# A change to a kernel

A Trainium2 kernel in raw Bass. Each change is traced through the code before it is run; then its result is given, and at the end why.

## The inputs

From the reference program:

~~~python
D_MODEL = 2048
BATCH = 1
SEQ = 256
DEPTH = 1
N_META = 16
RWKV_HEAD = 64
RWKV_HEADS = D_MODEL // RWKV_HEAD
RWKV_DIM = RWKV_HEADS * RWKV_HEAD
DECAY_LORA = 96
ICL_LORA = 96
GATE_LORA = 256
DECAY_SCALE = math.exp(-0.5)
GN_EPS = 64e-5
POOL_WINDOWS = (2, 4, 8, 16)
POOL_GROUPS = len(POOL_WINDOWS)
POOL_DIM = D_MODEL // 2
POOL_GROUP_DIM = POOL_DIM // POOL_GROUPS
N_BRANCHES = 2
RWKV_SPLITS = (RWKV_DIM, RWKV_DIM, RWKV_DIM, DECAY_LORA, ICL_LORA, GATE_LORA)
RWKV_COLS = sum(RWKV_SPLITS)
IN_COLS = RWKV_COLS + POOL_DIM + N_BRANCHES * D_MODEL
PEER_HEADS = 8
PEER_TOPK = 16
N_KEYS = 128
N_EXPERTS = N_KEYS * N_KEYS
PEER_KEY_DIM = 256
PEER_HALF = PEER_KEY_DIM // 2
PEER_BLOCK = 128
DN_ALPHA = (2.0 * DEPTH) ** 0.25
DN_BETA = (8.0 * DEPTH) ** -0.25
LN_EPS = 1e-5
kernel_name = 'hybrid_rwkv7_pool_peer_deepnorm'
_drawn_inputs = setup_inputs
def setup_inputs(seed: int = 0) -> dict:
    key = jax.random.key(seed)
    ks = iter(jax.random.split(key, 40))
    nrm = lambda shape, scale: jax.random.normal(next(ks), shape, jnp.float32) * scale
    uni = lambda shape, lo, hi: jax.random.uniform(next(ks), shape, jnp.float32, lo, hi)
    L, D = DEPTH, D_MODEL
    return {
        'x': nrm((BATCH, SEQ, D), 1.0),
        'meta_tokens': nrm((N_META, D), 1.0),
        'ln_in_g': 1.0 + nrm((D,), 0.05),
        'ln_in_b': nrm((D,), 0.05),
        'w_in': nrm((L, D, IN_COLS), D ** -0.5),
        'mu_shift': uni((L, RWKV_COLS), 0.0, 1.0),
        'w0': uni((L, RWKV_DIM), -4.0, 2.0),
        'w_w2': nrm((L, DECAY_LORA, RWKV_DIM), DECAY_LORA ** -0.5),
        'a0': nrm((L, RWKV_DIM), 0.5),
        'w_a2': nrm((L, ICL_LORA, RWKV_DIM), ICL_LORA ** -0.5),
        'w_g2': nrm((L, GATE_LORA, RWKV_DIM), GATE_LORA ** -0.5),
        'k_k': 0.85 + nrm((L, RWKV_DIM), 0.05),
        'k_a': 1.0 + nrm((L, RWKV_DIM), 0.05),
        'r_k': nrm((L, RWKV_HEADS, RWKV_HEAD), 0.1),
        'gn_g': 1.0 + nrm((L, RWKV_DIM), 0.05),
        'gn_b': nrm((L, RWKV_DIM), 0.05),
        'w_pool': nrm((L, POOL_GROUPS, POOL_GROUP_DIM, POOL_GROUP_DIM), POOL_GROUP_DIM ** -0.5),
        'pool_scale': 1.0 + nrm((L, POOL_DIM), 0.1),
        'b_gate': nrm((L, N_BRANCHES, D), 0.1),
        'w_branch_a': nrm((L, RWKV_DIM, D), RWKV_DIM ** -0.5),
        'w_branch_b': nrm((L, POOL_DIM, D), POOL_DIM ** -0.5),
        'w_out': nrm((L, D, D), DN_BETA * D ** -0.5),
        'ln1_g': 1.0 + nrm((L, D), 0.05),
        'ln1_b': nrm((L, D), 0.05),
        'w_q_peer': nrm((L, D, PEER_HEADS * PEER_KEY_DIM), D ** -0.5),
        'sub_keys': nrm((L, 2, N_KEYS, PEER_HALF), PEER_HALF ** -0.5),
        'u_table': nrm((L, N_EXPERTS, D), D ** -0.5),
        'v_table': nrm((L, N_EXPERTS, D), DN_BETA),
        'ln2_g': 1.0 + nrm((L, D), 0.05),
        'ln2_b': nrm((L, D), 0.05),
    }
def setup_inputs(seed=0):
    import zlib
    import numpy as np
    out = dict(_drawn_inputs(seed))
    spreads = {}
    factors = {}
    for name, (base, spread) in spreads.items():
        noise = np.random.default_rng([zlib.crc32(name.encode()), seed]).standard_normal(out[name].shape)
        drawn = base * np.exp(spread * noise) if base else spread * noise
        out[name] = __import__('jax').numpy.asarray(drawn.astype(out[name].dtype))
    for name, factor in factors.items():
        out[name] = (out[name] * factor).astype(out[name].dtype)
    return out
~~~

## The kernel

This version passes the check below. Parts that the changes do not touch are left out, as marked.

~~~python
import concourse.bass as bass
from concourse import mybir
from contextlib import ExitStack
import numpy as np
F32 = mybir.dt.float32
I32 = mybir.dt.int32
U32 = mybir.dt.uint32
F32R = mybir.dt.float32r
ALU = mybir.AluOpType
ACT = mybir.ActivationFunctionType
AX = mybir.AxisListType
P = 128
D = 2048
KT = D // P
META = 16
SEQ = 256
T = META + SEQ
TT = SEQ // P
# ... lines 19 to 21 left out
NCH = 5
# ... lines 23 to 34 left out
HEADS = 8
TOPK = 16
# ... lines 37 to 39 left out
C_ID, C_IOTA, NKEPT = 0, 128, 144
# ... lines 41 to 44 left out
HALF = CH // 2
ROW_ALIGN = 512
def constants():
    both = np.zeros((P, NKEPT + NCONST), np.float32)
    kept, c = both[:, :NKEPT], both[:, NKEPT:]
# ... lines 50 to 71 left out
class Core:
    def __init__(self, nc, ctx):
        self.nc, self.ctx, self.sems = nc, ctx, []
    def sem(self, name, kept=False):
        s = self.nc.alloc_semaphore(name)
        if not kept:
            self.sems.append(s)
        return s
# ... lines 80 to 82 left out
    def sb(self, name, shape, dt=F32, ctx=None, side="left", align=32):
        return (ctx or self.ctx).enter_context(self.nc.sbuf_tensor(name, shape, dt, side=side, align_bytes=align))
    def ps(self, name, shape, ctx):
        return ctx.enter_context(self.nc.psum_tensor(name, shape, F32))
    def open_weights(self, w, ctx):
        half = [P, KT // 2, P]
        self.w_raw, self.w_high, self.w_rest = ([self.sb(f"{n}{i}", half, ctx=ctx) for i in range(3)] for n in ("w_half", "w_half_high", "w_half_rest"))
        self.s_raw = [self.sem(f"w_half{i}", kept=True) for i in range(3)]
        self.s_rounded, self.s_split, self.s_used = (self.sem(n, kept=True) for n in ("w_half_rounded", "w_half_split", "w_half_used"))
        W, A, B = (x.rearrange("(k p) c -> p k c", p=P) for x in (w["w_in"][0], w["w_branch_a"][0], w["w_branch_b"][0]))
# ... lines 93 to 98 left out
    def open_routing(self):
# ... lines 100 to 106 left out
        self.sc, self.sc2 = self.sb("scores", [P, TT, 2, N_KEYS]), self.sb("scores_left", [P, 2, N_KEYS])
        self.sv, self.si, self.sif = self.sb("side_best", [P, 2, TOPK]), self.sb("side_index", [P, 2, TOPK], U32), self.sb("side_index_f", [P, 2, TOPK])
        self.cand, self.cand2 = self.sb("candidates", [P, TOPK, TOPK]), self.sb("candidates_left", [P, TOPK * TOPK])
        self.tv, self.ti = self.sb("top", [P, TOPK]), self.sb("top_pos", [P, TOPK], U32)
        self.pij, self.pf = self.sb("top_side_pos", [P, 2, TOPK], U32), self.sb("top_side_pos_f", [P, 2, TOPK])
        self.hot = self.sb("one_hot", [P, 2, TOPK, TOPK])
        self.ef, self.ex = self.sb("expert_sides", [P, 2, TOPK]), self.sb("expert_f", [P, TOPK])
        self.s_s, self.s_scored, self.s_shift, self.s_exp, self.s_idx = (self.sem(f"route_{n}") for n in ("scores", "scored", "shift", "exp", "idx"))
# ... lines 115 to 120 stand in the diff
    def query_part(self, h, i, kt):
        return self.query_w[h % 3][2 * kt // KT][:, kt % (KT // 2), i * P:(i + 1) * P]
    def load_half(self, sp, g):
        src, h, c0 = self.halves[g]
        wait(sp, self.s_split, g - 2)
        sp.dma_start(self.w_raw[g % 3][:], src[:, h * KT // 2:(h + 1) * KT // 2, c0:c0 + P]).then_inc(self.s_raw[g % 3], 16)
    def round_half(self, act, g):
        wait(act, self.s_used, g - 2)
        act.wait_ge(self.s_raw[g % 3], 16 * (g // 3) + 16)
        self.nc.scalar.copy(self.w_high[g % 3][:].bitcast(F32R), self.w_raw[g % 3][:]).then_inc(self.s_rounded, 1)
    def rest_half(self, dve, g):
        dve.wait_ge(self.s_rounded, g + 1)
        rest_bits(self.nc.vector, self.w_rest[g % 3][:], self.w_raw[g % 3][:], self.w_high[g % 3][:]).then_inc(self.s_split, 1)
def wait(eng, sem, value):
    if not isinstance(value, int) or value > 0:
        eng.wait_ge(sem, value)
def leading_bits(nc, high, x):
    return nc.vector.tensor_copy(high.bitcast(F32R), x)
def rest_bits(eng, low, x, high):
    return eng.tensor_tensor(low.bitcast(F32R), x, high, ALU.subtract)
def split(nc, high, low, x):
# ... lines 142 to 144 left out
def product(nc, out, wts, x, start, stop):
    (wh, wl), (xh, xl) = wts, x
    for n, (a, b) in enumerate(((wh, xh), (wh, xl), (wl, xh))):
        mm = nc.tensor.matmul(out, a.bitcast(F32R), b.bitcast(F32R), start=start and n == 0, stop=stop and n == 2)
    return mm
def front_stage(k, w):
    nc = k.nc
    with ExitStack() as ctx:
        sb = lambda name, shape: k.sb(name, shape, ctx=ctx)
        lraw, lhigh, lrest = (sb(f"lora_weights{n}", [P, KT, POOL0 - LORA0]) for n in ("", "_high", "_rest"))
        turned = [sb(f"x_turned{i}", [P, KT, P]) for i in range(TT)]
        meta_turned = sb("meta_turned", [P, KT, META])
        raw, gb_raw, gb = sb("raw_vectors", [P, 2, P]), sb("ln_in_rows", [2 * KT, P]), sb("ln_in_vectors", [P, 2 * KT])
# ... lines 158 to 160 left out
        tp = [*k.project, k.ps("turn", [P, 512], ctx)]
        pv = k.ps("turn_vectors", [P, 512], ctx)
        pp = [k.ps(f"lora_project{i}", [P, T], ctx) for i in range(4)]
        s_meta, s_x = k.sem("in_meta"), [k.sem("in_x0"), k.sem("in_x1")]
        s_id, s_gb_raw, s_gb_turn, s_gb = k.sem("in_identity"), k.sem("in_ln_rows"), k.sem("in_ln_turned"), k.sem("in_ln_vectors")
        s_const, s_zero, s_raw, s_pv, s_om = (k.sem(f"in_{n}") for n in ("const", "zero", "raw", "vectors_turned", "one_minus_mu"))
        s_var, s_rstd, s_h = k.sem("in_var"), k.sem("in_rstd"), k.sem("in_h")
        s_turn, s_meta_ev, s_ev, s_hT = k.sem("in_turned"), k.sem("in_meta_evacuated"), k.sem("in_evacuated"), k.sem("in_hT")
        s_w, s_wround, s_wsplit = [k.sem(f"lora_w{g}") for g in range(4)], k.sem("lora_rounded"), k.sem("lora_split")
        s_mm, s_own, s_mix, s_wide = k.sem("lora_projected"), k.sem("lora_own"), k.sem("lora_mixed"), k.sem("in_gamma_beta")
        ident = k.kept[:, C_ID:C_ID + P]
# ... lines 172 to 174 left out
        QK, HK = KT // 4, KT // 2
        block = ctx.enter_context(nc.Block())
        @block.sync
        def _(sp):
            for t in range(TT):
                sp.dma_start(k.h[:, t, :], w["x"][0, t * P:(t + 1) * P, :]).then_inc(s_x[t], 16)
            src = w["w_in"][0].rearrange("(k p) c -> p k c", p=P)
            for g in range(4):
                sp.dma_start(lraw[:, QK * g:QK * g + QK, :], src[:, QK * g:QK * g + QK, LORA0:POOL0]).then_inc(s_w[g], 16)
            for g in range(3):
                k.load_half(sp, g)
            sp.dma_start(k.const[:], w["consts"][:, NKEPT:NKEPT + NCONST]).then_inc(s_const, 16)
            for n, (dst, g) in enumerate(((gam, "ln_in_g"), (bet, "ln_in_b"))):
                sp.wait_ge(s_hT, 2 + PIECES.index((n, 3)))
                sp.dma_start(dst, row_broadcast(w[g])).then_inc(s_wide, 16)
            for g in range(3, 6):
                k.load_half(sp, g)
            sp.wait_ge(s_const, 16)
        @block.gpsimd
        def _(pool):
            mu = w["mu_shift"][0, 0:3 * D].rearrange("(r c) -> r c", c=P)
            nc.gpsimd.memset(raw[:], 0.0).then_inc(s_zero, 1)
# ... lines 197 to 203 left out
            for r in rows:
                done = 0
                while done < r.shape[0]:
                    n = min(r.shape[0] - done, P - at % P)
                    pool.dma_start(raw[at % P:at % P + n, at // P, :], r[done:done + n, :]).then_inc(s_raw, 16)
# ... lines 209 to 213 left out
        def _(pe):
            pe.wait_ge(s_id, 16)
            pe.wait_ge(s_gb_raw, 32)
            nc.tensor.transpose(pv[:, 256:256 + 2 * KT], gb_raw[:], ident[0:2 * KT, 0:2 * KT]).then_inc(s_gb_turn, 1)
# ... lines 218 to 221 left out
            def turn(n):
# ... lines 223 to 226 left out
                if n > 2:
                    pe.wait_ge(s_ev, n - 2)
# ... lines 229 to 236 left out
            nc.tensor.transpose(pv[:, P:2 * P], raw[:, 1, :], ident).then_inc(s_pv, 1)
            def project(i, g):
# ... lines 239 to 243 left out
            def quarter_ready(g):
                pe.wait_ge(s_hT, 1 + TT * (g + 1))
# ... lines 246 to 253 left out
            for i in ORDER4:
# ... lines 255 to 258 left out
                mm.then_inc(s_mm, 1)
            for kt in range(KT):
                g, kh = divmod(kt, HK)
                if kh == 0:
                    pe.wait_ge(k.s_split, g + 1)
                mm = product(nc, k.project[0][:, 0:T], (k.w_high[g][:, kh, :], k.w_rest[g][:, kh, :]),
                             (k.hT_high[:, kt, :], k.hT[:, kt, :]), kt == 0, kt == KT - 1)
                if kh == HK - 1:
                    mm.then_inc(k.s_used, 1)
        @block.scalar
        def _(act):
            act.dma_start(xm, w["meta_tokens"]).then_inc(s_meta, 16)
            act.dma_start(k.kept[:], w["consts"][:, 0:NKEPT]).then_inc(s_id, 16)
# ... lines 272 to 279 left out
            nc.scalar.copy(gb[:], pv[:, 256:256 + 2 * KT]).then_inc(s_gb, 1)
            def round_lora(g):
                act.wait_ge(s_w[g], 16)
                nc.scalar.copy(lhigh[:, QK * g:QK * g + QK, :].bitcast(F32R), lraw[:, QK * g:QK * g + QK, :]).then_inc(s_wround, 1)
# ... lines 284 to 286 left out
            for n, (t, q) in enumerate(PIECES):
# ... lines 288 to 292 left out
                for j in range(4):
                    kt = 4 * q + j
                    ins = nc.scalar.activation(turned[t][:, kt, :], tp[(n + 1) % 3][:, j * P:(j + 1) * P], ACT.Identity,
# ... lines 296 to 319 left out
        def _(dve):
# ... lines 321 to 335 left out
            def rounded(n):
# ... lines 337 to 394 left out
            def residual(g, op, t):
                v.tensor_tensor(k.h[:, t, :], k.h[:, t, :], g, op)
# ... lines 397 to 448 left out
def rwkv_stage(k, w):
    nc = k.nc
    with ExitStack() as ctx:
        sb = lambda name, shape: k.sb(name, shape, ctx=ctx)
        two = lambda name, shape: [sb(f"{name}{i}", shape) for i in range(2)]
        three = lambda name, shape: [sb(f"{name}{i}", shape) for i in range(3)]
        HK = KT // 2
# ... lines 456 to 524 left out
        def _(pe):
            at, lead = [KT], [KT]
            def f(n, b, par):
                for _ in range(n):
# ... lines 529 to 531 left out
                    tile, kt = divmod(at[0], KT)
                    g, kh = divmod(at[0], HK)
# ... lines 534 to 744 left out
        def _(dve):
# ... lines 746 to 819 left out
            def Z(i, p, par):
                if i == 0:
# ... lines 822 to 826 left out
                    n.tensor_tensor(yb[:], yb[:], block_mask(C_M1 + HALF, NCH), ALU.add).then_inc(q["Y"], 1)
# ... lines 828 to 842 left out
            def T_(i, p, par):
                wait(dve, q["WT"], p * 5 + i)
                c0 = chunks(i).start
                if i in CARRIED:
                    both = inv[1][:, 0:TP].rearrange("p (c b t) -> p b c t", b=2, t=HALF)
                    n.tensor_tensor(yz[:], yz[:], both, ALU.add).then_inc(q["Y"], 1)
# ... lines 849 to 853 left out
                add = c3(inv[1][:, c0 * HALF:NCH * HALF], HALF)
                if i == LEVELS - 1:
                    wait(dve, q["Yfull"], p + 1)
                    y = ys[par][:, c0:, HALF:CH]
                    n.tensor_tensor(y, y, add, ALU.add).then_inc(q["Y"], 1)
                    return
                n.tensor_tensor(yb[:, c0:], yb[:, c0:], add, ALU.add).then_inc(q["Y"], 1)
# ... lines 861 to 866 left out
            def s_(c, p, par):
                if c < NCH - 1:
# ... lines 869 to 871 left out
                    if c:
                        ins = n.scalar_tensor_tensor(out=new, in0=s_ps, scalar=end, in1=spc[:], op0=ALU.mult, op1=ALU.add)
                    else:
                        ins = n.tensor_scalar(new, s_ps, end, None, ALU.mult)
                    ins.then_inc(q["S"], 1)
# ... lines 877 to 894 left out
            def gy(_, p, par):
# ... lines 896 to 898 left out
                rest_bits(n, k.ya_rest[:, p, :], yc[:], k.ya_high[:, p, :]).then_inc(q["done"], 1)
# ... lines 900 to 923 left out
def quarter(c):
    return slice(c * 512, (c + 1) * 512)
def row_broadcast(v):
    return v.rearrange("(a d) -> a d", a=1).to_broadcast((P, D))
def merge_stage(k, w):
    nc = k.nc
    groups = len(POOL_WINDOWS)
    with ExitStack() as ctx:
        HK = KT // 2
        parts = [(n, h) for n, kts in enumerate((KT, KT, KT, KT // 2)) for h in range(kts // HK)]
        PARTS = len(parts)
        gt = [k.sb(f"merge_gates{i}", [P, 2, SEQ], ctx=ctx) for i in range(2)]
        ps = [[k.project[n] if (i, n) in ((0, 0), (0, 1)) else k.ps(f"merge_ps{i}{n}", [P, 512], ctx) for n in range(4)] for i in range(2)]
        wm = k.pool_mix
        earlier = list(k.sems)
        s_wm, s_mix, s_window = [k.sem(f"pool_wm{g}") for g in range(groups)], k.sem("pool_mixed"), k.sem("pool_window")
        sums = [k.const[:, i * T:(i + 1) * T] for i in range(2)]
# ... lines 941 to 946 stand in the diff
            return ps[1][m // 2][:, m % 2 * SEQ:m % 2 * SEQ + SEQ]
        @block.sync
        def _(sp):
            for g in range(groups):
                sp.dma_start(wm[:, g, :, :], w["w_pool"][0, g].rearrange("(j p) d -> p j d", p=P)).then_inc(s_wm[g], 16)
            for g in range(first + GATES + 3, last):
# ... lines 953 to 959 stand in the diff
                hs = [j for j, (o, _) in enumerate(parts) if o == n]
                for j in hs:
                    g = first + m * PARTS + j
                    pe.wait_ge(k.s_split, g + 1)
                    for kh in range(HK):
                        kt = parts[j][1] * HK + kh
                        mm = product(nc, ps[m % 2][n][:, 0:SEQ], [x[g % 3][:, kh, :] for x in (k.w_high, k.w_rest)],
# ... lines 967 to 969 left out
                    mm.then_inc(k.s_used, 1)
# ... lines 971 to 981 left out
            for m in range(KT):
                wait(pe, s_done, m - 1)
                if m == 1:
                    pe.wait_ge(s_yb, 2 * groups)
                if m:
                    tile(m, 0, h)
                    tile(m, 1, h)
                tile(m, 2, (k.ya_high, k.ya_rest), None if m else mix)
# ... lines 990 to 995 stand in the diff
                for j, (n, h) in enumerate(parts):
                    g = first + m * PARTS + j
                    if first + GATES + 2 <= g + 3 < last:
                        k.round_half(act, g + 3)
                    if j == 0 and m:
                        act.wait_ge(s_sum, m)
                        nc.scalar.copy(k.mT_high[:, m - 1, :].bitcast(F32R), gt[(m - 1) % 2][:, 0, :]).then_inc(s_high, 1)
                    if n < 2 and h == 1:
                        wait(act, s_done, m - 1)
# ... lines 1005 to 1010 stand in the diff
                            nc.scalar.activation(k.ybT_high[:, y, :].bitcast(F32R), mixed(y), ACT.Copy,
                                                 scale=k.pool_scale[:, y:y + 1]).then_inc(s_yb_high, 1)
            act.wait_ge(s_sum, KT)
            nc.scalar.copy(k.mT_high[:, KT - 1, :].bitcast(F32R), gt[(KT - 1) % 2][:, 0, :]).then_inc(s_high, 1)
        @block.vector
        def _(dve):
            v = nc.vector
# ... lines 1018 to 1023 stand in the diff
                    g = first + m * PARTS + j
                    if first + GATES + 1 <= g + 3 < last:
                        k.rest_half(dve, g + 3)
                    if j == 0 and m:
                        keep(m - 1)
                    if m == 0 and j == 3:
                        for y in range(2 * groups):
# ... lines 1031 to 1040 stand in the diff
                        v.drain()
                        v.tensor_tensor(gt[m % 2][:, 0, :], gt[m % 2][:, 0, :], gt[m % 2][:, 1, :], ALU.add).then_inc(s_sum, 1)
            keep(KT - 1)
def residual(k, x, ps):
    return k.nc.vector.scalar_tensor_tensor(out=x, in0=x, scalar=ALPHA, in1=ps, op0=ALU.mult, op1=ALU.add)
def exps(k, act, h, t):
    act.wait_ge(k.s_shift, 2 * h + t + 1)
    k.nc.scalar.activation(k.gates[:, t, h, :], k.gates[:, t, h, :], ACT.Exp).then_inc(k.s_exp, 1)
# ... lines 1049 to 1062 left out
def route(k, dve, h, t):
# ... lines 1064 to 1074 left out
    v.tensor_tensor(k.gates[:, t, h, :], tv[:], tv[:, 0:1].to_broadcast((P, TOPK)), ALU.subtract).then_inc(k.s_shift, 1)
# ... lines 1076 to 1086 left out
    v.scalar_tensor_tensor(out=ex[:], in0=ef[:, 0], scalar=float(N_KEYS), in1=ef[:, 1], op0=ALU.mult, op1=ALU.add)
    d()
    v.tensor_copy(k.idx[:, t, h, :], ex[:]).then_inc(k.s_idx, 1)
def out_stage(k, w):
    nc = k.nc
    NB, QK = D // 512, KT // 4
# ... lines 1093 to 1102 stand in the diff
        s_pair_turn, s_pair, s_side_mm, s_side = (k.sem(n) for n in ("mean_std_turn", "mean_std", "side_mm", "side"))
        vec_raw, pair = k.cand2[0:2 * KT, 0:P], k.tv[:, 0:2]
# ... lines 1105 to 1121 stand in the diff
                        sp.dma_start(vec_raw[i * KT:(i + 1) * KT, :], w[name][0].rearrange("(r c) -> r c", c=P)).then_inc(s_key_in, 16)
                if g in (4, 5):
                    k.load_query(sp, w, 0, g - 4)
                if g in (7, 8):
                    dst, src = ((k.gam, "ln1_g"), (k.bet, "ln1_b"))[g - 7]
                    sp.dma_start(dst[:], row_broadcast(w[src][0])).then_inc(k.s_gb, 16)
                if g in (11, 13):
                    k.load_query(sp, w, 2, g // 2 - 5)
            for i in range(2):
                sp.wait_ge(s_split, QUARTERS - 1 + i)
                k.load_query(sp, w, 1, i)
        @block.tensor
# ... lines 1134 to 1140 stand in the diff
                    mm = part(n, q4, t, kh)
                return mm
            def turn(c):
                pe.wait_ge(s_ev, TT * c + 1)
                if c == 1:
# ... lines 1146 to 1151 left out
            def query(c):
                if c == 0:
                    pe.wait_ge(k.s_query_w[0], 32)
                for kt in range(4 * c, 4 * c + 4):
                    pe.wait_ge(s_tc, kt + 1)
                    for i in range(2):
# ... lines 1158 to 1168 stand in the diff
                for t in range(TT):
                    if q4 == 0 and n > 1:
                        pe.wait_ge(s_ev, TT * (n - 2) + t + 1)
                    mm = whole(n, q4, t)
                    if q4 == 3 and t == 0:
                        mm.then_inc(s_mm, 1)
                if q4 < 3:
                    mm.then_inc(s_used, 1)
# ... lines 1177 to 1182 stand in the diff
                    nc.tensor.transpose(tp[0][:, 2 * P:2 * P + 2 * KT], vec_raw, ident[0:2 * KT, 0:2 * KT]).then_inc(s_key_turn, 1)
                if n and q4 == 1:
                    turn(n - 1)
                if n and q4 == 3:
                    query(n - 1)
            last = NB - 1
            for q4 in range(4):
                pe.wait_ge(s_split, 4 * last + q4 + 1)
                if q4 == 0:
                    pe.wait_ge(s_ev, TT * (last - 2) + 1)
                mm = whole(last, q4, 0)
                if q4 == 1:
                    turn(last - 1)
            mm.then_inc(s_mm, 1)
            query(last - 1)
            turn(last)
            pe.wait_ge(s_ev, TT * (last - 2) + 2)
# ... lines 1200 to 1206 stand in the diff
                mm = nc.tensor.matmul(tp[0][0:2, i * P:(i + 1) * P], k.qT[i][:, GB], k.kT[:, i, :], start=True, stop=True)
            mm.then_inc(s_side_mm, 1)
            part(last, 0, 1, 2)
            pe.wait_ge(s_ev, TT * (last - 1) + 1)
            pe.wait_ge(s_pair, 1)
# ... lines 1212 to 1217 left out
            for q4 in range(1, 4):
                mm = whole(last, q4, 1)
            mm.then_inc(s_mm, 1)
        @block.scalar
        def _(act):
            def rounded(g):
                if g >= 4:
# ... lines 1225 to 1245 stand in the diff
                if g == 8:
                    act.wait_ge(s_key_turn, 1)
                    nc.scalar.copy(k.kT[:], tp[0][:, 0:2 * P].rearrange("p (s c) -> p s c", s=2)).then_inc(s_key, 1)
                    nc.scalar.copy(k.h1T[:, :, GB], tp[0][:, 2 * P:2 * P + 2 * KT].rearrange("p (c k) -> p k c", c=2)).then_inc(s_key, 1)
# ... lines 1250 to 1256 left out
            for i in range(2):
                nc.scalar.copy(k.qT[i][:, 0:P + 2], raw_query[i][:, 0:P + 2]).then_inc(s_q, 1)
            act.wait_ge(s_side_mm, 1)
            nc.scalar.copy(side, tp[0][0:2, 0:2 * P].rearrange("p (s c) -> p s c", s=2)).then_inc(s_side, 1)
            act.wait_ge(s_smm, 1)
            for i in range(2):
                ins = nc.scalar.activation(k.sc[:, 0, i, :], score[i], ACT.Copy, scale=k.rs[:, 0, 2:3])
            ins.then_inc(k.s_s, 1)
            exps(k, act, 0, 0)
        @block.vector
# ... lines 1267 to 1277 stand in the diff
                nc.vector.drain()
                nc.vector.bn_stats(k.stats[:, 0, NB - 1, :], x(NB - 1))
                norm_variance(nc, k.stats[:, 0], k.mv[:, 0], k.rs[:, 0]).then_inc(s_var, 1)
                nc.vector.tensor_scalar(pair[:, 0:1], k.mv[:, 0, 0:1], -1.0, None, ALU.mult)
                dve.wait_ge(s_rt, 1)
                norm_refine(nc, k.rs[:, 0])
                nc.vector.tensor_tensor(pair[:, 1:2], k.rs[:, 0, 0:1], k.rs[:, 0, 2:3], ALU.mult).then_inc(s_rstd, 1)
                dve.wait_ge(k.s_gb, 32)
# ... lines 1286 to 1300 stand in the diff
                    evacuate(n, t)
                nc.vector.drain()
                for t in range(TT):
                    nc.vector.bn_stats(k.stats[:, t, n, :], k.h[:, t, quarter(n)])
                for g in range(4 * n + 7, min(4 * n + 11, QUARTERS)):
# ... lines 1306 to 1308 left out
def route_peer_stage(k, w, out):
    nc = k.nc
    RU, RV, RD, UNIT = 6, 5, 8, 4
    AHEAD = 3
    TAIL = UNIT
    SLOTS = TT * HEADS * TOPK
    UNITS = SLOTS // UNIT
    PER_HEAD = TOPK // UNIT
    PER_TILE = UNITS // TT
    CLOSER = PER_TILE + 8
# ... lines 1319 to 1326 stand in the diff
        gam, bet, stats, mv, rs = k.gam, k.bet, k.stats, k.mv, k.rs
        y, rows = (k.third[:, i * KT // 2:(i + 1) * KT // 2, :].rearrange("p k c -> p (k c)") for i in range(2))
        pick = sb("row_of_two", [2, 2, P])
        acc0, late = k.bank[0:4], k.bank[4:8]
        acc, pq, pk = (acc0, late), late[0:2], late[2:4]
        s_tp, s_tc, s_h, s_h0 = k.sem("peer_turn"), k.sem("peer_turned"), k.sem("ln1_second"), k.sem("ln1_first")
        s_qmm, s_q, s_smm, s_s = k.sem("route_q_mm"), k.sem("route_q"), k.sem("route_s_mm"), k.s_s
        s_scored, s_idx, s_exp, s_gate = k.s_scored, k.s_idx, k.s_exp, k.sem("route_gate")
        s_var1, s_rt1 = k.sem("ln1_second_var"), k.sem("ln1_second_root")
        s_u = [k.sem(f"up_arrived{i}") for i in range(RU)]
        s_v = [k.sem(f"down_arrived{i}") for i in range(RV)]
        s_dot, s_gelu, s_weight, s_diag, s_added = k.sem("peer_dot"), k.sem("peer_gelu"), k.sem("peer_weight"), k.sem("peer_diag"), k.sem("peer_added")
        s_tail = k.sem("peer_tail")
        s_pick, s_row, s_wide = k.sem("row_pick"), k.sem("ln2_row"), k.sem("ln2_wide")
        WIDE_MM, WIDE_COPY = (PER_TILE - 8, PER_TILE - 4), (PER_TILE - 4, PER_TILE)
        s_aid, s_gb, s_var, s_root, s_norm, s_out = k.sem("peer_aid"), k.sem("ln2_rows"), k.sem("peer_var"), k.sem("peer_root"), k.sem("peer_norm"), k.sem("peer_out")
        ident = k.kept[:, C_ID:C_ID + P]
# ... lines 1344 to 1347 left out
        def last(t, c):
# ... lines 1349 to 1355 left out
        def _(sp):
            for h in range(3, HEADS):
                sp.wait_ge(s_qmm, 2 * (h - 3) + 2)
                for i in range(2):
                    k.load_query(sp, w, h, i)
            sp.wait_ge(s_qmm, 2 * max(range(2, HEADS, 3)) + 2)
            for i, n in enumerate(("ln2_g", "ln2_b")):
                sp.dma_start(rows[i:i + 1, :], w[n]).then_inc(s_gb, 16)
            for t in range(TT):
                for i, c in enumerate(WRITE[t]):
                    sp.wait_ge(s_norm, 4 * t + i + 1)
                    sp.dma_start(out[0, t * P:(t + 1) * P, quarter(c)], y[:, quarter(c)]).then_inc(s_out, 16)
            sp.wait_ge(s_out, 16 * 4 * TT)
        @block.gpsimd
        def _(pool):
            for u in range(UNITS + 1):
                for i in range(UNIT):
                    if u < UNITS:
                        n = UNIT * u + i
                        t, h, j = place(n)
                        if j == 0:
# ... lines 1377 to 1389 stand in the diff
            def query(h, part, parts):
                for m in range(2 * KT * part // parts, 2 * KT * (part + 1) // parts):
                    i, kt = divmod(m, KT)
                    if kt == 0:
                        pe.wait_ge(k.s_query_w[h % 3], 32 * (h // 3) + 32)
                        pe.wait_ge(s_q, 2 * h - 1 + i)
                    mm = nc.tensor.matmul(pq[i][:, 0:SEQ], k.query_part(h, i, kt), k.h1T[:, kt, :], start=(kt == 0), stop=(kt == KT - 1))
                    if kt == KT - 1:
                        mm.then_inc(s_qmm, 1)
            def score(h, where=range(TT)):
# ... lines 1400 to 1409 left out
            def second_head(t):
                for i in range(2):
# ... lines 1412 to 1414 left out
                    for kt in range(KT):
                        if i == 0 and t == 0 and kt % 4 == 0:
                            pe.wait_ge(s_tc, kt // 4 + 1)
# ... lines 1418 to 1421 left out
            def widen(i):
                if i == 0:
                    pe.wait_ge(s_gb, 32)
                    pe.wait_ge(s_pick, 2)
                    pe.wait_ge(s_q, 2 * HEADS)
                    pe.wait_ge(s_s, 2 * HEADS)
                else:
                    pe.wait_ge(s_wide, 4)
                for c in range(4):
                    nc.tensor.matmul(late[c][:], pick[:, i, :], rows[0:2, quarter(c)], start=True, stop=True).then_inc(s_row, 1)
# ... lines 1432 to 1458 left out
            for u in range(UNITS):
# ... lines 1460 to 1463 left out
                for i in range(UNIT):
                    n = UNIT * u + i
                    t = n // (HEADS * TOPK)
                    pe.wait_ge(s_v[n % RV], 16 * (n // RV) + 16)
# ... lines 1468 to 1488 left out
        def _(act):
            def query(h):
                for i in range(2):
                    act.wait_ge(s_qmm, 2 * h + i + 1)
                    act.wait_ge(s_smm, h)
                    nc.scalar.copy(k.qT[i][:], pq[i][:, 0:SEQ]).then_inc(s_q, 1)
            def scores(h, t):
# ... lines 1496 to 1498 left out
                for i in range(2):
                    ins = nc.scalar.copy(k.sc[:, t, i, :], pk[i][:, t * P:(t + 1) * P])
                ins.then_inc(s_s, 1)
# ... lines 1502 to 1506 left out
            def second_tile():
                turned(1)
                for i in range(2):
                    act.wait_ge(s_qmm, i + 1)
                    nc.scalar.copy(k.qT[i][:, P:SEQ], pq[i][:, P:SEQ]).then_inc(s_q, 1)
# ... lines 1512 to 1514 left out
            def diagonal(u):
                act.wait_ge(s_weight, u + 1)
                for n in range(UNIT * u, UNIT * (u + 1)):
                    if n >= RD:
                        act.wait_ge(s_added, n - RD + 1)
                    nc.scalar.activation(dg[n % RD][:], ident, ACT.Copy, scale=weights[:, n:n + 1]).then_inc(s_diag, 1)
# ... lines 1521 to 1525 left out
            for u in range(UNITS):
# ... lines 1527 to 1544 left out
                if u in WIDE_COPY:
                    i = WIDE_COPY.index(u)
                    for c in range(4):
                        act.wait_ge(s_row, 4 * i + c + 1)
                        nc.scalar.copy((gam, bet)[i][:, quarter(c)], late[c][:]).then_inc(s_wide, 1)
# ... lines 1550 to 1556 left out
        def _(dve):
            v, d = nc.vector, nc.vector.drain
            v.tensor_scalar(aid[:], ident, ALPHA, None, ALU.mult).then_inc(s_aid, 1)
            for i in range(2):
                v.tensor_copy(pick[:, i, :], ident[0:2, i:i + 1].to_broadcast((2, P))).then_inc(s_pick, 1)
            def gate(h, t):
                dve.wait_ge(s_exp, 2 * h + t + 1)
                v.tensor_reduce(gsum[:], k.gates[:, t, h, :], AX.X, ALU.add)
                d()
                v.reciprocal(grec[:], gsum[:])
                d()
# ... lines 1568 to 1574 stand in the diff
                dve.wait_ge(s_gelu, u + 1)
                dve.wait_ge(s_gate, 2 * h + t + 1)
                v.tensor_tensor(weights[:, UNIT * u:UNIT * (u + 1)], dots[:, UNIT * u:UNIT * (u + 1)], k.gates[:, t, h, j:j + UNIT],
                                ALU.mult).then_inc(s_weight, 1)
            def second_norm(c):
                x = lambda c: k.h[:, 1, quarter(c)]
                norm_scale(nc, x(c), rs[:, 1], bet[:, quarter(c)]).then_inc(s_h, 1)
# ... lines 1582 to 1584 left out
            def finish(part):
                if part == 0:
                    dve.wait_ge(s_added, HEADS * TOPK)
# ... lines 1588 to 1602 left out
                for c in own:
                    norm_scale(nc, y[:, quarter(c)], rs[:, 0], bet[:, quarter(c)]).then_inc(s_norm, 1)
            def tail():
# ... lines 1606 to 1609 left out
                for n in range(SLOTS - TAIL, SLOTS):
                    d()
                    dve.wait_ge(s_v[n % RV], 16 * (n // RV) + 16)
# ... lines 1613 to 1626 left out
                for c in WRITE[1]:
                    norm_scale(nc, y[:, quarter(c)], rs[:, 1], bet[:, quarter(c)]).then_inc(s_norm, 1)
# ... lines 1629 to 1631 left out
            for c in range(2, 4):
                norm_scale(nc, k.h[:, 0, quarter(c)], rs[:, 0], bet[:, quarter(c)]).then_inc(s_h0, 1)
# ... lines 1634 to 1667 left out
def program(nc, w, out):
    ctx = ExitStack()
    with ctx:
        k = Core(nc, ctx)
        k.lora_tiles = ((LORA0, DECAY_LORA), (LORA0 + DECAY_LORA, ICL_LORA),
                        (POOL0 - GATE_LORA, P), (POOL0 - P, P))
        k.kept = k.sb("constants_kept", [P, NKEPT])
# ... lines 1675 to 1680 stand in the diff
            k.pool_scale = k.sb("pool_scale_t", [P, POOL_DIM // P], ctx=front)
# ... lines 1682 to 1688 stand in the diff
            k.project = [k.ps(f"project{i}", [P, 512], gates) for i in range(2)]
            front_stage(k, w)
            k.ya_high, k.ya_rest = (k.sb(f"yaT_{n}", [P, KT, SEQ], ctx=front) for n in ("high", "rest"))
            k.pool_in = k.sb("pool_in", [P, POOL_DIM // P, T], ctx=front)
            rwkv_stage(k, w)
            k.ybT = k.sb("ybT", [P, KT // 2, SEQ], ctx=front)
            k.ybT_high = k.sb("ybT_high", [P, KT // 2, SEQ], ctx=front)
            k.out_raw = [k.sb(f"out_w{i}", [P, 4, 512], side="right") for i in range(2)]
            merged = ExitStack()
            with ExitStack() as pool:
                k.pool_mix = k.sb("pool_mix", [P, len(POOL_WINDOWS), 2, 2 * P], ctx=pool, side="right")
# ... lines 1700 to 1711 stand in the diff
_INS = ["x", "meta_tokens", "ln_in_g", "ln_in_b", "w_in", "mu_shift", "w0", "w_w2", "a0", "w_a2", "w_g2", "k_k", "k_a", "r_k",
        "gn_g", "gn_b", "w_pool", "pool_scale", "b_gate", "w_branch_a", "w_branch_b", "w_out", "ln1_g", "ln1_b", "w_q_peer",
        "sub_keys", "u_table", "v_table", "ln2_g", "ln2_b"]
def kernel(**inputs):
# ... lines 1716 to 1727 left out
~~~

## The check

Each version is built for the chip and then run in the instruction-level simulator with its race detector on. The run must end, and the outputs must be finite and agree with the reference within bounds. A version can fail by a data race, a semaphore race, a deadlock, NaN or inf, wrong values, a read of memory that it has not written, or a refusal by the build. The simulator fills memory that was never written with NaN and refuses most reads of bytes that still belong to an earlier tile. The race detector takes semaphore waits and drains, with what follows from them, as order. Queue order serves between TensorE's matmuls and transposes, except in the row-tile case below; on another engine it does not order a compute instruction's write after an earlier compute instruction's read, whatever the distance. It also counts as data races, when nothing orders them, two engines on one PSUM bank and 32-partition quadrant, reads included; two matmuls from different row tiles of one tiling mode into one bank and quadrant; and two Pool instructions in which different Q7 cores both read or both write the same 16 partitions, the cores being counted from each operand's start partition. A wait on an engine's compute instruction covers its earlier compute instructions. Most reads of SBUF or PSUM bytes last written under another tensor's name are refused, padding included.

## Change 1, to the kernel above

~~~diff
--- before.py
+++ after.py
@@ -115,6 +115,12 @@
         self.keys, self.kT = self.sb("keys", [P, 2, P]), self.sb("keysT", [P, 2, P])
         self.qT = [self.sb(f"queryT{i}", [P, SEQ]) for i in range(2)]
         self.s_query_w, self.s_gb = [self.sem(f"query_w{i}") for i in range(3)], self.sem("ln1_gamma_beta")
+    def out_part(self, t, i):
+        return t[:].rearrange("p k t -> p (k t)")[:, 2048 * i:2048 * (i + 1)].rearrange("p (k c) -> p k c", c=512)
+    def load_out(self, sp, w, g):
+        n, q4 = divmod(g, 4)
+        src = w["w_out"][0].rearrange("(k p) c -> p k c", p=P)
+        sp.dma_start(self.out_raw[g % 2][:], src[:, 4 * q4:4 * q4 + 4, quarter(n)]).then_inc(self.s_out_w[g % 2], 16)
     def load_query(self, eng, w, h, i):
         src = w["w_q_peer"][0].rearrange("(k p) c -> p k c", p=P)
         eng.dma_start(self.query_w[h % 3][i], src[:, i * KT // 2:(i + 1) * KT // 2, h * 2 * P:(h + 1) * 2 * P]).then_inc(self.s_query_w[h % 3], 16)
@@ -941,6 +947,8 @@
         s_yb_high, s_yb = k.sem("pool_y_high"), k.sem("pool_y")
         s_gate, s_sum, s_high, s_done = k.sem("merge_gate"), k.sem("merge_sum"), k.sem("merge_high"), k.sem("merge_done")
         first, last = k.merge_at, k.merge_at + KT * PARTS
+        out_parts = [[k.out_part(x, i) for i in range(2)] for x in (k.hT, k.hT_high)]
+        gates_read = last - PARTS + 4
         k.release_sems(earlier)
         block = ctx.enter_context(nc.Block())
         def mixed(m):
@@ -953,7 +961,10 @@
                 k.load_half(sp, g)
                 if g == first + 14:
                     for i in range(2):
-                        sp.dma_start(k.out_raw[i][:], w["w_out"][0].rearrange("(k p) c -> p k c", p=P)[:, 4 * i:4 * i + 4, 0:512]).then_inc(k.s_out_w[i], 16)
+                        k.load_out(sp, w, i)
+            for g in range(2, 4):
+                sp.wait_ge(k.s_out_split, g - 1)
+                k.load_out(sp, w, g)
         @block.tensor
         def _(pe):
             def tile(m, n, xs, between=None):
@@ -990,6 +1001,14 @@
                 if m == 0:
                     pe.wait_ge(s_yb, 2 * groups)
                 tile(m, 3, (k.ybT_high, k.ybT))
+            pe.wait_ge(k.s_out_split, 1)
+            pe.wait_ge(s_sum, KT - 1)
+            pe.wait_ge(s_done, 4)
+            for kh in range(4):
+                for t in range(TT):
+                    mm = product(nc, ps[0][t][:], [x[:, kh, t * P:(t + 1) * P] for x in (k.mT_high, k.mT)],
+                                 [x[:, kh, :] for x in out_parts[0]], kh == 0, False)
+            mm.then_inc(k.s_out_used, 1)
         @block.scalar
         def _(act):
             for m in range(KT):
@@ -1005,6 +1024,11 @@
                         act.wait_ge(k.s_used, g + 1)
                         nc.scalar.activation(gt[m % 2][:, n, :], ps[m % 2][n][:, 0:SEQ], ACT.Sigmoid,
                                              bias=k.vec[:, V_BG0 + n, m:m + 1]).then_inc(s_gate, 1)
+                    if m == KT - 1 and (n, h) == (2, 0):
+                        act.wait_ge(k.s_used, gates_read)
+                        for i in range(2):
+                            act.wait_ge(k.s_out_w[i], 16)
+                            nc.scalar.copy(out_parts[i][0].bitcast(F32R), k.out_raw[i][:]).then_inc(k.s_out_round, 1)
                     if m == 0 and j == 3:
                         for y in range(2 * groups):
                             act.wait_ge(s_mix, y // 2 * 2 + 2)
@@ -1018,6 +1042,9 @@
             def keep(m):
                 dve.wait_ge(s_high, m + 1)
                 rest_bits(v, k.mT[:, m, :], gt[m % 2][:, 0, :], k.mT_high[:, m, :]).then_inc(s_done, 1)
+            def rest_out(i):
+                dve.wait_ge(k.s_out_round, i + 1)
+                rest_bits(v, out_parts[i][1], k.out_raw[i][:], out_parts[i][0]).then_inc(k.s_out_split, 1)
             pool_window(nc, k.pool_in[:, 2 * groups - 1, :], sums, POOL_WINDOWS[-1]).then_inc(s_window, 1)
             for m in range(KT):
                 for j, (n, h) in enumerate(parts):
@@ -1031,10 +1058,14 @@
                             dve.wait_ge(s_yb_high, y // 2 * 2 + 2)
                             v.scalar_tensor_tensor(out=k.ybT[:, y, :].bitcast(F32R), in0=mixed(y), scalar=k.pool_scale[:, y:y + 1],
                                                    in1=k.ybT_high[:, y, :], op0=ALU.mult, op1=ALU.subtract).then_inc(s_yb, 1)
+                    if m == KT - 1 and (n, h) == (2, 1):
+                        rest_out(0)
                     if n == 2 and h == 1:
                         dve.wait_ge(s_gate, 2 * m + 2)
                         dve.wait_ge(k.s_used, g + 1)
                         v.tensor_tensor(gt[m % 2][:, 0, :], gt[m % 2][:, 0, :], ps[m % 2][2][:, 0:SEQ], ALU.mult)
+                    if m == KT - 1 and n == 3:
+                        rest_out(1)
                     if n == 3:
                         dve.wait_ge(k.s_used, g + 1)
                         v.tensor_tensor(gt[m % 2][:, 1, :], gt[m % 2][:, 1, :], ps[m % 2][3][:, 0:SEQ], ALU.mult)
@@ -1093,10 +1124,11 @@
     QUARTERS = 4 * NB
     with ExitStack() as ctx:
         raw = k.out_raw
-        wh, wt = ([k.sb(f"out_w{n}{i}", [P, QK, 512], ctx=ctx) for i in range(4)] for n in ("_high", "_rest"))
-        tp, ps = k.bank[0:4], (k.bank[4:6], k.bank[6:8])
-        s_w, s_first_round, s_first = k.s_out_w, k.sem("out_first_rounded"), k.sem("out_first_split")
-        s_round, s_split, s_used, s_mm, s_ev = (k.sem(f"out_{n}") for n in ("rounded", "split", "used", "mm", "evacuated"))
+        wh, wt = ([k.out_part(k.hT_high, n) if i == 1 else k.sb(f"out_w{('_high', '_rest')[n]}{i}", [P, QK, 512], ctx=ctx)[:] for i in range(4)]
+                  for n in range(2))
+        tp, ps = k.bank[0:4], (k.bank[0:2], k.bank[6:8], k.bank[4:6], k.bank[6:8])
+        s_w, s_round, s_split, s_used = k.s_out_w, k.s_out_round, k.s_out_split, k.s_out_used
+        s_mm, s_ev = (k.sem(f"out_{n}") for n in ("mm", "evacuated"))
         s_key_in, s_key_turn, s_key = k.sem("key_in"), k.sem("key_turn"), k.sem("key")
         s_var, s_rt, s_rstd, s_tp, s_tc = (k.sem(f"ln1_{n}") for n in ("var", "root", "rstd", "turn", "turned"))
         s_qmm, s_q, s_smm = k.sem("first_query_mm"), k.sem("first_query"), k.sem("first_score_mm")
@@ -1105,17 +1137,16 @@
         flat = k.hot[:].rearrange("p i n a -> p (i n a)")
         side, pair_t = flat[0:2, 0:2 * P].rearrange("p (s c) -> p s c", s=2), flat[0:2, 2 * P:3 * P]
         raw_query = tp[2:4]
-        score = (tp[1][:, 0:P], ps[0][0][:, 0:P])
+        score = (tp[1][:, 0:P], ps[2][0][:, 0:P])
         GB = slice(P, P + 2)
-        W = w["w_out"][0].rearrange("(k p) c -> p k c", p=P)
         ident = k.kept[:, C_ID:C_ID + P]
         block = ctx.enter_context(nc.Block())
         @block.sync
         def _(sp):
             for g in range(2, QUARTERS):
-                n, q4 = divmod(g, 4)
-                wait(sp, s_split, g - 1)
-                sp.dma_start(raw[g % 2][:], W[:, q4 * QK:(q4 + 1) * QK, quarter(n)]).then_inc(s_w[g % 2], 16)
+                if g > 3:
+                    sp.wait_ge(s_split, g - 1)
+                    k.load_out(sp, w, g)
                 if g == 3:
                     sp.dma_start(k.keys[:], w["sub_keys"][0].rearrange("s k c -> k s c")).then_inc(s_key_in, 16)
                     for i, name in enumerate(("ln1_g", "ln1_b")):
@@ -1134,7 +1165,7 @@
         def _(pe):
             def part(n, q4, t, kh):
                 g, kt = 4 * n + q4, q4 * QK + kh
-                return product(nc, ps[n % 2][t][:], [x[:, kt, t * P:(t + 1) * P] for x in (k.mT_high, k.mT)],
+                return product(nc, ps[n][t][:], [x[:, kt, t * P:(t + 1) * P] for x in (k.mT_high, k.mT)],
                                (wh[g % 4][:, kh, :], wt[g % 4][:, kh, :]), kt == 0, kt == KT - 1)
             def whole(n, q4, t):
                 for kh in range(QK):
@@ -1158,11 +1189,6 @@
                         mm = nc.tensor.matmul(raw_query[i][:, 0:P + 2], k.query_part(0, i, kt), k.h1T[:, kt, 0:P + 2],
                                               start=(kt == 0), stop=(kt == KT - 1))
                 return mm
-            for kh in range(QK):
-                (pe.wait_ge(s_first, kh + 1) if kh < QK - 1 else pe.wait_ge(s_split, 1))
-                for t in range(TT):
-                    mm = part(0, 0, t, kh)
-            mm.then_inc(s_used, 1)
             for g in range(1, QUARTERS - 4):
                 n, q4 = divmod(g, 4)
                 pe.wait_ge(s_split, g + 1)
@@ -1177,6 +1203,7 @@
                 else:
                     mm.then_inc(s_mm, 1)
                 if g == 4:
+                    pe.wait_ge(s_ev, TT)
                     pe.wait_ge(s_key_in, 48)
                     for i in range(2):
                         nc.tensor.transpose(tp[0][:, i * P:(i + 1) * P], k.keys[:, i, :], ident)
@@ -1200,7 +1227,7 @@
             part(last, 0, 1, 0)
             query(last).then_inc(s_qmm, 1)
             pe.wait_ge(s_rstd, 1)
-            nc.tensor.transpose(ps[0][1][0:2, 0:P], pair, ident).then_inc(s_pair_turn, 1)
+            nc.tensor.transpose(ps[2][1][0:2, 0:P], pair, ident).then_inc(s_pair_turn, 1)
             part(last, 0, 1, 1)
             for i in range(2):
                 pe.wait_ge(s_q, i + 1)
@@ -1225,21 +1252,17 @@
                     n, q4 = divmod(g - 4, 4)
                     (act.wait_ge(s_used, 3 * n + q4 + 1) if q4 < 3 else act.wait_ge(s_mm, TT * n + 2))
                 act.wait_ge(s_w[g % 2], 16 * (g // 2) + 16)
-                nc.scalar.copy(wh[g % 4][:].bitcast(F32R), raw[g % 2][:]).then_inc(s_round, 1)
+                nc.scalar.copy(wh[g % 4].bitcast(F32R), raw[g % 2][:]).then_inc(s_round, 1)
             def root(t):
                 act.wait_ge(s_var, t + 1)
                 nc.scalar.activation(k.rs[:, t, 2:3], k.rs[:, t, 1:2], ACT.Sqrt).then_inc(s_rt, 1)
-            act.wait_ge(s_w[0], 16)
-            for kh in range(QK):
-                ins = nc.scalar.copy(wh[0][:, kh, :].bitcast(F32R), raw[0][:, kh, :])
-                (ins.then_inc(s_first_round, 1) if kh < QK - 1 else ins.then_inc(s_round, 1))
             def turned(c):
                 act.wait_ge(s_tp, c + 1)
                 for j in range(4):
                     kt = 4 * c + j
                     nc.scalar.activation(k.h1T[:, kt, 0:P], tp[(c + 1) % 2][:, j * P:(j + 1) * P], ACT.Copy,
                                          scale=k.h1T[:, kt, P:P + 1]).then_inc(s_tc, 1)
-            for g in range(1, QUARTERS):
+            for g in range(2, QUARTERS):
                 rounded(g)
                 if g == 4:
                     nc.scalar.activation(k.rs[:, 0, 3:4], ident[:, 0:1], ACT.Sqrt)
@@ -1267,11 +1290,11 @@
         def _(dve):
             def rest(g):
                 dve.wait_ge(s_round, g + 1)
-                rest_bits(nc.vector, wt[g % 4][:], raw[g % 2][:], wh[g % 4][:]).then_inc(s_split, 1)
+                rest_bits(nc.vector, wt[g % 4], raw[g % 2][:], wh[g % 4]).then_inc(s_split, 1)
             def evacuate(n, t):
                 dve.wait_ge(s_mm, TT * n + t + 1)
                 x = k.h[:, t, quarter(n)]
-                residual(k, x, ps[n % 2][t][:]).then_inc(s_ev, 1)
+                residual(k, x, ps[n][t][:]).then_inc(s_ev, 1)
             def first_tile():
                 x = lambda c: k.h[:, 0, quarter(c)]
                 evacuate(NB - 1, 0)
@@ -1286,15 +1309,12 @@
                 dve.wait_ge(s_tp, 4)
                 norm_centre(nc, x(0), x(0), k.mv[:, 0], k.gam[:, quarter(0)])
                 dve.wait_ge(s_pair_turn, 1)
-                nc.vector.tensor_copy(pair_t, ps[0][1][0:2, 0:P]).then_inc(s_pair, 1)
+                nc.vector.tensor_copy(pair_t, ps[2][1][0:2, 0:P]).then_inc(s_pair, 1)
                 norm_centre(nc, x(1), x(1), k.mv[:, 0], k.gam[:, quarter(1)])
                 nc.vector.drain()
                 for c in range(2):
                     norm_scale(nc, x(c), k.rs[:, 0], k.bet[:, quarter(c)])
-            for kh in range(QK):
-                (dve.wait_ge(s_first_round, kh + 1) if kh < QK - 1 else dve.wait_ge(s_round, 1))
-                rest_bits(nc.vector, wt[0][:, kh, :], raw[0][:, kh, :], wh[0][:, kh, :]).then_inc(s_first if kh < QK - 1 else s_split, 1)
-            for g in range(1, 7):
+            for g in range(2, 7):
                 rest(g)
             for n in range(NB - 1):
                 for t in range(TT):
@@ -1319,8 +1339,9 @@
     with ExitStack() as ctx:
         sb = lambda name, shape, dt=F32: k.sb(name, shape, dt, ctx=ctx)
         gsum, grec = sb("gate_sum", [P, 1]), sb("gate_rsum", [P, 1])
-        ur = [k.sb(f"up_rows{i}", [P, D], ctx=ctx, align=ROW_ALIGN) for i in range(RU)]
-        vr = [k.sb(f"down_rows{i}", [P, D], ctx=ctx, align=ROW_ALIGN) for i in range(RV)]
+        ur = [k.sb(f"up_rows{i}", [P, D], ctx=ctx, align=ROW_ALIGN)[:] for i in range(RU)]
+        vr = [k.sb(f"down_rows{i}", [P, D], ctx=ctx, align=ROW_ALIGN)[:] for i in range(RV - 2)]
+        vr += [nc.alloc_sbuf_tensor_at(f"down_rows{RV - 2 + i}", [P, D], F32, offset=k.hT_high_at + 4 * D * i)[:] for i in range(2)]
         dg = [sb(f"diagonal{i}", [P, P]) for i in range(RD)]
         dots, weights = sb("dots", [P, SLOTS]), sb("weights", [P, SLOTS])
         aid = sb("alpha_identity", [P, P])
@@ -1377,13 +1398,13 @@
                             pool.wait_ge(s_idx, 2 * h + t + 1)
                         if n >= RU:
                             pool.wait_ge(s_dot, n - RU + 1)
-                        pool.indirect_dma_start(ur[n % RU][:], None, w["u_table"][0],
+                        pool.indirect_dma_start(ur[n % RU], None, w["u_table"][0],
                                                 bass.IndirectOffsetOnAxis(ap=k.idx[:, t, h, j:j + 1], axis=0)).then_inc(s_u[n % RU], 16)
                     for n in due(u)[len(due(u)) * i // UNIT:len(due(u)) * (i + 1) // UNIT]:
                         t, h, j = place(n)
                         if n >= RV:
                             pool.wait_ge(s_added, n - RV + 1)
-                        pool.indirect_dma_start(vr[n % RV][:], None, w["v_table"][0],
+                        pool.indirect_dma_start(vr[n % RV], None, w["v_table"][0],
                                                 bass.IndirectOffsetOnAxis(ap=k.idx[:, t, h, j:j + 1], axis=0)).then_inc(s_v[n % RV], 16)
         @block.tensor
         def _(pe):
@@ -1568,7 +1589,7 @@
                 v.tensor_scalar(k.gates[:, t, h, :], k.gates[:, t, h, :], grec[:], None, ALU.mult).then_inc(s_gate, 1)
             def dot(n):
                 dve.wait_ge(s_u[n % RU], 16 * (n // RU) + 16)
-                v.tensor_tensor_reduce(ur[n % RU][:], ur[n % RU][:], k.h[:, n // (HEADS * TOPK), :], 1.0, 0.0, ALU.mult, ALU.add,
+                v.tensor_tensor_reduce(ur[n % RU], ur[n % RU], k.h[:, n // (HEADS * TOPK), :], 1.0, 0.0, ALU.mult, ALU.add,
                                        dots[:, n:n + 1]).then_inc(s_dot, 1)
             def weigh(u):
                 t, h, j = place(UNIT * u)
@@ -1675,6 +1696,8 @@
         k.h = k.sb("h", [P, TT, D])
         k.idx = k.sb("experts", [P, TT, HEADS, TOPK], I32)
         k.gates = k.sb("gates", [P, TT, HEADS, TOPK])
+        k.hT_high_at = -(-nc.sbuf_base // 32) * 32
+        k.hT_high = k.sb("hT_high", [P, KT, T])
         with ExitStack() as front:
             k.const = k.sb("constants", [P, NCONST], ctx=front)
             k.vec = k.sb("vectors", [P, NVEC, PAIRS], ctx=front)
@@ -1682,7 +1705,6 @@
             k.mu_lora = k.sb("mu_lora", [P, 4], ctx=front)
             k.om_lora = k.sb("one_minus_mu_lora", [P, 4], ctx=front)
             k.hT = k.sb("hT", [P, KT, T], ctx=front)
-            k.hT_high = k.sb("hT_high", [P, KT, T], ctx=front)
             k.lora = k.sb("lora", [P, 4, T], ctx=front)
             k.open_weights(w, front)
             gates = ExitStack()
@@ -1700,12 +1722,12 @@
             k.mT = k.sb("mergedT", [P, KT, SEQ], ctx=merged, side="right")
             k.mT_high = k.sb("mergedT_high", [P, KT, SEQ], ctx=merged, side="right")
             k.s_out_w = [k.sem(f"out_w{i}", kept=True) for i in range(2)]
-            with gates:
-                merge_stage(k, w)
+            k.s_out_round, k.s_out_split, k.s_out_used = (k.sem(f"out_{n}", kept=True) for n in ("rounded", "split", "used"))
+            merge_stage(k, w)
         k.h1T = k.sb("h1T", [P, KT, SEQ])
         k.open_routing()
-        with ExitStack() as banks:
-            k.bank = [k.ps(f"bank{i}", [P, 512], banks) for i in range(8)]
+        with gates as banks:
+            k.bank = k.project + [k.ps(f"bank{i}", [P, 512], banks) for i in range(2, 8)]
             with merged:
                 out_stage(k, w)
             route_peer_stage(k, w, out)
~~~

### Trace

1. The diff in its order.
- `out_part`, `load_out`: two 2048-element views of a `[P, KT, T]` tile; loads of `out_raw[g % 2]` on `s_out_w[g % 2]`.
- Merge setup: `out_parts` over `hT` and `hT_high`, `gates_read`.
- Merge SP: loads 0 and 1 as before, then 2 and 3 behind `s_out_split`.
- Merge PE: quarter 0 of output block 0 into `ps[0][0..1]`, `s_out_used`.
- Merge ACT and DVE: rounding and remainder of quarters 0 and 1.
- `out_stage`: `wh[1]`/`wt[1]` in `hT_high`; `ps` is banks 0-1, 6-7, 4-5, 6-7; kept semaphores; first-quarter blocks removed; new `s_ev` wait at g = 4; `score` and the pair transpose renamed to `ps[2]`.
- Route stage: `vr[3]`, `vr[4]` placed over `hT_high`; `ur`, `vr` become APs.
- Program: `hT_high` moved to permanent storage, three kept semaphores, `gates` PSUM kept to the end.

2. View shapes. `hT` has 16 * 272 = 4352 elements per partition. Parts cover 0..2047 and 2048..4095, each viewed as [P, 4, 512], the same shape as `out_raw[i]`. In bounds.

3. Are `hT` and `hT_high` free when ACT overwrites them? `parts` is (0,0),(0,1),(1,0),(1,1),(2,0),(2,1),(3,0), so PARTS = 7. The last gate half of m = 15 is g = last-7+3, and `s_used` reaches last-3 after it. `gates_read = last - PARTS + 4` = last-3. Tiles 2 and 3 read `ya` and `ybT`, so no later product reads `hT`. DVE writes the second views only after `dve.wait_ge(k.s_out_round, i + 1)`, which inherits this wait. Closed by `act.wait_ge(k.s_used, gates_read)`.

4. Can the new ACT and DVE waits form a cycle at m = 15? ACT at j = 3 has rounded half last-1 and done the gate activation; at j = 4 there is no further half (g+3 = last). Its wait needs gate halves only, whose remainders DVE made at earlier trips. DVE makes the remainder of last-1 at j = 3 and reaches `rest_out(0)` at j = 5, after ACT's copies can run. The copies need `s_out_w[i]` at 16, loaded at g = first+14. `rest_out(1)` sits at j = 6. PE tiles 2 and 3 need only splits already issued. No cycle. The product into `gt[1][:, 0]` at j = 5 still meets `v.drain()` before the sum.

5. Is PSUM clear for the early product? m = 15 uses `ps[1]`; m = 14 was the last user of `ps[0][0]` and `ps[0][1]`, read by the ACT sigmoids. `pe.wait_ge(s_sum, KT - 1)` asks for 15, that is m = 14's sum, which DVE issued after `s_gate` 30. DVE may still read `ps[1][2..3]`, other banks. `mixed` is also in `ps[1]`. The operands `mT[:, 0..3]` come from `keep(0..3)`: `s_done` 4, each behind its `s_high`. The weight views come from `s_out_split` 1. All three waits are needed and present.

6. The raw buffers. Load 2 overwrites `out_raw[0]` after `s_out_split` 1: DVE has read it, and it had waited for ACT's copy 0. Load 3 waits for 2 similarly. `s_out_w[0]` goes 16 then 32; ACT's wait for 16 precedes the second load through round and split, so no foreign increment meets it. `rounded(2)` waits 16*(2//2)+16 = 32. The loads may be in flight across the stage, but buffer and semaphore are permanent and kept, so `release_sems(earlier)` does not touch them.

7. Does the accumulation survive between stages? `gates` holds only `project` through the merge in the printed lines, and remains open; `k.bank = k.project + ...` makes `k.bank[0:2]` the same tensors. Merge issues start at kh = 0 with stop False; `part(0, q4, ...)` for q4 = 1..3 has `kt == 0` false and stops at kt = 15. Nothing writes those banks between. The Trainium skill's PSUM page says that a matmul without the first flag adds where bits are set. They are set over all 512 columns and 128 partitions. PSUM totals 2 + 6 = 8 banks in both stages.

8. Counts in `out_stage`. `s_used` begins at 1, `s_split` and `s_round` at 2. PE g = 1 waits split 2. ACT g = 2 and 3 write fresh tiles; g = 4 waits used 1 and fills a new `wh[0]`; g = 5 waits used 2, so PE's g = 1 reads of `hT_high` are finished; g = 6 waits used 3; g = 7 waits `s_mm` 2. SP g = 4 waits split 3, which is `rest(2)`. DVE's first trip is `rest(2)` waiting round 3. The last quarter, 15, waits split 14 on SP. The removed waits on `s_first` covered only quarter 0, now consumed in merge.

9. Does bank 0 or 1 get reused too early? At g = 4 the key transposes write `tp[0]`, bank 0, which held block 0. `pe.wait_ge(s_ev, TT)` asks for both evacuations. DVE reaches them after `rest(6)`, which needs used 3 and raw load 6 (split 5), neither dependent on the g = 4 transposes. `turn(0)` writes `tp[1]`, bank 1, at g = 5, after that same wait; its own `s_ev` 1 alone would be too weak. Bank 1 is therefore covered by the earlier wait on the PE queue.

10. The other banks. n = 1 takes 6-7, n = 2 takes 4-5 for the first time, n = 3 takes 6-7 after `s_ev` 3 for t = 0 and 4 for t = 1. `score[1]` in bank 4 follows `s_ev` 5. The pair transpose in bank 5 follows `s_rstd` 1, incremented by DVE after `evacuate(2, 1)`. Closed.

11. Aliased rows. `vr[3]` and `vr[4]` take 8192 bytes each, 16384 of `hT_high`'s 17408. Every row is gathered whole under its new name before `s_v` lets it be read. The last reads as `wh[1]` belong to quarter 13, in the earlier stage. `hT_high_at` rounds `nc.sbuf_base` up to 32 just before the allocation with the default alignment of 32; whether that attribute is the running left pointer is builder behaviour and is not decided here. The 512 alignment is lost, but the Trainium skill's SBUF page asks only for element alignment.

12. Space. The out stage gains 17408 and drops two 8192-byte tiles: +1024. The route stage also drops two rows: +1024. Left side in the out stage: kept 576, h 16384, idx and gates 2048, hT_high 17408, h1T 16384 make 52800. The routing tiles that are printed add 12224: scores 3072, side tiles 384, candidates 2048, top 128, positions 256, hot 2048, sides 192, keys 2048, queries 2048. Gamma and beta (16384), two query buffers (32768) and small statistics (256) are assumed, since lines 100 to 106 are left out. That gives 114432; six weight tiles make 163584; the right side has 49152. Sum 212736 against about 208 KiB. The fit is narrow and the unseen lines prevent certainty, yet no printed line shows an overflow. In the route stage the same estimate, with the 512 padding and the 1024-byte `pick`, is 212480.

13. Legality. New copies and subtractions are SBUF to SBUF on ACT and DVE, written as F32R, so the matmul operands have the right form. `[:, quarter(c)]` on an AP in the remaining users of `vr` is a plain slice.

14. Weighing. No race, cycle or stale read appears. The riskiest new access is the key transpose into bank 0 together with `turn(0)` into bank 1; `pe.wait_ge(s_ev, TT)` closes both. The residual risk is the build's space limit and the address taken for the aliased rows. A pass is expected.

Verdict before the run: it passes the check (chance of passing: 80 in 100).

### Result

The version passed the check. It also gave the right result on a Trainium2 chip.

## Why change 1 passed

A near version read memory that it had not written, or went out of bounds:

~~~text
RuntimeError: Attempt to read data for psum tensor bank0 (id: 21) accessed memory that's potentially conflicting with
  - project0 (line 86, 
~~~

From that version to this one:

~~~diff
--- before.py
+++ after.py
@@ -1724,10 +1724,9 @@
             k.s_out_w = [k.sem(f"out_w{i}", kept=True) for i in range(2)]
             k.s_out_round, k.s_out_split, k.s_out_used = (k.sem(f"out_{n}", kept=True) for n in ("rounded", "split", "used"))
-            with gates:
-                merge_stage(k, w)
+            merge_stage(k, w)
         k.h1T = k.sb("h1T", [P, KT, SEQ])
         k.open_routing()
-        with ExitStack() as banks:
-            k.bank = [k.ps(f"bank{i}", [P, 512], banks) for i in range(8)]
+        with gates as banks:
+            k.bank = k.project + [k.ps(f"bank{i}", [P, 512], banks) for i in range(2, 8)]
             with merged:
                 out_stage(k, w)
~~~

The fragile place is the accumulation that now crosses two stages. `merge_stage` issues four k-tiles into `ps[0][t]`, which are `k.project[0]` and `k.project[1]`, with `stop` False. `out_stage` adds twelve more into `k.bank[0:2]`, and `evacuate(0, t)` reads the sum.

`k.bank = k.project + [...]` makes both stages use the same tensors, and `with gates as banks` keeps them allocated until the route stage ends. The merge product's `kh == 0` starts the sum, `part` for q4 = 1..3 never starts again, and no printed line writes those banks in between.

The near version closed `gates` after the merge and opened eight new tensors named `bank0` to `bank7`. Its message names a read of `bank0` that conflicts with `project0`. The reading instruction is not printed; likely it is the accumulation or the evacuation of block 0. The deciding rule comes from the check and the message: most reads of bytes last written under another tensor's name are refused.

The Trainium skill's PSUM page says that the written bits belong to physical PSUM, so an equal address would keep the sum. The near version on a chip is not run.

Reuse of bank 0 by the key transposes is held by `pe.wait_ge(s_ev, TT)`.

The trace in hindsight. The forecast was right. Step 7 decided it: the banks stay open, are the same tensors, and the sum is not restarted.

Step 5 is false in "All three waits are needed". `pe.wait_ge(s_done, 4)` adds nothing: the same queue has already passed `wait(pe, s_done, m - 1)` with m = 15, which is 14. `s_sum` 15 also follows from `s_out_split` 1, because `rest_out(0)` comes after the m = 14 sum on DVE.

Step 12 assumed unprinted tiles; step 11 left the meaning of `nc.sbuf_base` open. The build, the simulator pass and the correct chip result settle that space sufficed and that the placed rows did no harm. Step 10 relied on where `first_tile` is called, and step 13 on users of `vr`, both in left-out lines.

To carry over. When an accumulation is started in one stage and finished in the next, check that both stages address the PSUM bank through the same tensor object and that its allocation stays open in between, since this checker refuses most reads of bytes last written under another name.
